# A change to a kernel

A Trainium2 kernel in Tile. Each change is traced through the code before it is run; then its result is given, and at the end why.

## The inputs

From the reference program:

~~~python
D_MODEL = 2048
BATCH = 1
SEQ = 256
DEPTH = 1
MIX_WIDTH = D_MODEL
HEAD_DIM = 128
ATTN_WIDTH = MIX_WIDTH // 2
ATTN_HEADS = ATTN_WIDTH // HEAD_DIM
POOL_WIDTH = MIX_WIDTH - ATTN_WIDTH
POOL_WINDOWS = (2, 4, 8, 16)
POOL_GROUPS = len(POOL_WINDOWS)
POOL_GROUP_WIDTH = POOL_WIDTH // POOL_GROUPS
IN_WIDTH = 3 * ATTN_WIDTH + POOL_WIDTH
MOBA_BLOCK = 256
MOBA_TOPK = 3
Q_CHUNK = 64
REL_BUCKETS = 32
REL_MAX_DIST = 1024
D_FF = 256 * ((8 * D_MODEL // 3 + 255) // 256)
CONV_WIDTH = 3
EPS = 1e-6
NEG = -1e30
kernel_name = 'hybrid_moba_pool_convffn'
_drawn_inputs = setup_inputs
def setup_inputs(seed: int = 0) -> dict:
    key = jax.random.key(seed)
    ks = jax.random.split(key, 16)
    f32 = jnp.float32
    nrm = lambda k, shape, s: jax.random.normal(k, shape, f32) * s
    return {
        'x': nrm(ks[0], (BATCH, SEQ, D_MODEL), 1.0),
        'attn_norm_g': 1.0 + nrm(ks[1], (DEPTH, D_MODEL), 0.02),
        'w_in': nrm(ks[2], (DEPTH, D_MODEL, IN_WIDTH), D_MODEL ** -0.5),
        'q_norm_g': 1.0 + nrm(ks[3], (DEPTH, HEAD_DIM), 0.02),
        'k_norm_g': 1.0 + nrm(ks[4], (DEPTH, HEAD_DIM), 0.02),
        'rel_bias': nrm(ks[5], (ATTN_HEADS, REL_BUCKETS), 0.5),
        'pool_w': nrm(ks[6], (DEPTH, POOL_GROUPS, POOL_GROUP_WIDTH, POOL_GROUP_WIDTH), POOL_GROUP_WIDTH ** -0.5),
        'pool_scale': 1.0 + nrm(ks[7], (DEPTH, POOL_WIDTH), 0.1),
        'w_out': nrm(ks[8], (DEPTH, MIX_WIDTH, D_MODEL), MIX_WIDTH ** -0.5),
        'ffn_norm_g': 1.0 + nrm(ks[9], (DEPTH, D_MODEL), 0.02),
        'w_up': nrm(ks[10], (DEPTH, D_MODEL, 2 * D_FF), D_MODEL ** -0.5),
        'conv_w': nrm(ks[11], (DEPTH, CONV_WIDTH, 2 * D_FF), CONV_WIDTH ** -0.5),
        'conv_b': nrm(ks[12], (DEPTH, 2 * D_FF), 0.01),
        'w_down': nrm(ks[13], (DEPTH, D_FF, D_MODEL), D_FF ** -0.5),
    }
def setup_inputs(seed=0):
    import zlib
    import numpy as np
    out = dict(_drawn_inputs(seed))
    spreads = {}
    factors = {'attn_norm_g': 4.403, 'q_norm_g': 8.0, 'k_norm_g': 8.0, 'ffn_norm_g': 4.177, 'conv_b': 8.0}
    for name, (base, spread) in spreads.items():
        noise = np.random.default_rng([zlib.crc32(name.encode()), seed]).standard_normal(out[name].shape)
        drawn = base * np.exp(spread * noise) if base else spread * noise
        out[name] = __import__('jax').numpy.asarray(drawn.astype(out[name].dtype))
    for name, factor in factors.items():
        out[name] = (out[name] * factor).astype(out[name].dtype)
    return out
~~~

## The kernel

This version passes the check below. Parts that the changes do not touch are left out, as marked.

~~~python
from contextlib import ExitStack
import numpy as np
import concourse.bass as bass
import concourse.tile as tile
from concourse import mybir
from concourse._compat import with_exitstack
F32 = mybir.dt.float32
F32R = mybir.dt.float32r
AF = mybir.ActivationFunctionType
OP = mybir.AluOpType
AX = mybir.AxisListType
P = 128
D = 2048
S = 256
NT = S // P
HD = 128
NH = 8
KT = D // P
DFF = 5632
NF = DFF // P
# ... lines 21 to 31 left out
C_FFN, C_PS, C_QG, C_KG, C_CW, C_CB = 0, 16, 24, 25, 26, 26 + 3 * 2 * NF
NPAR = C_CB + 2 * NF
OK = (0, 2, 4, 6, 12, 14, 8, 10)
V_TILES = [((k, 0), (k, 1)) for k in range(KT - 2)] + [((KT - 2, b), (KT - 1, b)) for b in range(2)]
THIRDS = ((0, 8), (8, 16), (16, 22))
MIXED = {8: ((0, 2, 3, 4, 5, 6), (0, 2, 3, 5, 6)), 6: ((0, 2, 3, 4), (0, 1, 2, 3))}
SETS = {8: ({2: 2, 4: 3, 5: 1, 6: 2}, {0: 3, 2: 2, 3: 1, 5: 0, 6: 1}), 6: ({2: 3, 4: 2}, {0: 1, 1: 3, 2: 0, 3: 1})}
STORED = ((0, 10, 0, 0, 0, 8), (0, 18, 0, 0, 2, 4), (0, 26, 0, 0, 4, 7), (0, 34, 0, 0, 6, 6), (0, 42, 0, 1, 0, 6), (0, 50, 0, 1, 2, 6), (1, 10, 1, 0, 0, 8), (1, 18, 1, 0, 2, 4), (1, 26, 1, 0, 4, 7), (1, 34, 1, 0, 6, 6), (1, 42, 1, 1, 0, 6), (1, 50, 1, 1, 2, 6), (2, 10, 2, 0, 0, 8), (2, 18, 2, 0, 2, 4), (2, 26, 2, 0, 4, 7), (2, 34, 2, 1, 1, 8))
HELD = (0, 4, 10)
KEPT = 12
HALVED = 2
TAIL = (10, 6)
# ... lines 44 to 51 stand in the diff
SUMS = 20
def cells(nq):
    free, out = {"c": [0, 2 * KEPT], "sx": [0, SUMS], "cl": [0, 2 * (KT - KEPT)]}, []
    for g in range(nq):
        js = SUMMED[nq]
        wants = [("hid", 3 if g < len(js) and all(js[g] in m for m in MIXED[nq]) else 4)]
# ... lines 58 to 63 left out
    assert all(tag != "cl" or nq == 8 and g >= 6 for g, parts in enumerate(out) for _, tag, _, _ in parts), out
# ... lines 65 to 73 left out
class Joined:
    def __init__(self, starts, *tiles):
        self.starts, self.tiles = starts, list(tiles)
# ... lines 77 to 85 left out
        self.tiles = tiles
# ... lines 87 to 89 left out
def layer(ctx: ExitStack, tc: tile.TileContext, xT, xtok, wts, par, rel_d, ident_d, icnt_d, out):
    nc = tc.nc
    ctx.enter_context(tc.manual_schedule())
    keep = ctx.enter_context(tc.tile_pool(name="keep", bufs=1))
    wpool = ctx.enter_context(tc.tile_pool(name="wpool", bufs=1))
    mm = ctx.enter_context(tc.tile_pool(name="mm", bufs=2, space=bass.MemoryType.PSUM))
# ... lines 96 to 98 left out
    early = ectx.enter_context(tc.tile_pool(name="early", bufs=1))
    def acc(name):
        return mm.tile([P, 2, 512], F32, name=name, tag="acc")
    def aux(name):
        return mm.tile([P, 2, 512], F32, name=name, tag="aux", bufs=1)
    def small(name):
        return sm.tile([P, 512], F32, name=name, tag="small")
    def smalls(name):
        return Banks(small(name), small(name))
    pv = keep.tile([P, NPAR], F32, name="pv")
    def col(c):
        return pv[:, c:c + 1]
    raws, wparts, shift, late = {}, {}, {}, {}
    seven, stored = {}, {}
    def raw_tile():
        return wpool.tile([P, CH], F32, name="raw", tag="raw", bufs=RAWS)
# ... lines 115 to 130 left out
    def whole(c, name):
        n, ring = rings[name]
        return ring[:, c % n * (CH + ROW) + shift.get(2 * c, 0):][:, :CH]
    held = {}
# ... lines 135 to 138 left out
        held[place] = u
        return whole(u // 2, name)[:, half * HALF:(half + 1) * HALF]
    def raw(u):
        return raws[u // 2][:, (u % 2) * HALF:(u % 2 + 1) * HALF]
    def split_piece(u, lo, n, w=None):
# ... lines 144 to 146 left out
        w = raw(u)[:, lo:lo + n] if w is None else w
        nc.scalar.activation(wh, w, AF.Copy)
        nc.vector.tensor_tensor(wl, w, wh.bitcast(F32), op=OP.subtract)
    by_halves = {2}
    def raw_of(u):
        return raw(u - 1 if u - 1 in seven else u + 1 if u in seven else u)
    def split_high(u):
        wparts[u] = wpart(u, "wh"),
        nc.scalar.activation(wparts[u][0], raw_of(u), AF.Copy)
# ... lines 156 to 183 left out
        w = late["early"] = keep.tile([P, CH], F32, name="w", tag="cl")
# ... lines 185 to 246 left out
    def k_tiles(name):
        return Joined(HELD, keep.tile([P, HELD[1], 2, S], F32R, name=name, tag="h"), k_part(name, 1), k_part(name, 2))
    def c_head(name):
        return keep.tile([P, KEPT, 2, S], F32R, name=name, tag="c")
    def c_tail(name):
        return keep.tile([P, KT - KEPT, 2, S], F32R, name=name, tag="cl")
    def c_tiles(name, tail):
        return Joined((0, KEPT), c_head(name), c_tail(tail))
    def k_part(name, i):
        return keep.tile([P, 6, 2, S], F32R, name=name, tag=f"h{i}")
    xh = k_tiles("xh")
    xboth = keep.tile([P, KEPT * 2 * S], F32, name="xboth", tag="c")
    xsq = keep.tile([P, 2, 4 * S], F32, name="xsq", tag="cl"), early.tile([P, 2, 4 * S], F32, name="xsq", tag="s0")
    ident = keep.tile([P, P], F32, name="ident")
    ones = keep.tile([P, P], F32, name="ones")
    G0 = (KT - 1) * S
    W0 = G0 + KT + S
    def xin(k):
        o = (k - 1) * S if k else G0 + KT
# ... lines 266 to 271 left out
    PAIRS = range(6, KT, 2)
    def x_high(k):
        nc.scalar.activation(xh[:, k, 0, :], xin(k), AF.Copy, scale=gain(k))
    def x_low(k):
        nc.vector.scalar_tensor_tensor(xh[:, k, 1, :], xin(k), gain(k),
                                       xh[:, k, 0, :].bitcast(F32), op0=OP.mult, op1=OP.subtract)
# ... lines 278 to 282 left out
    ps = small("ps_start")
# ... lines 284 to 296 left out
    nc.vector.tensor_scalar(xh[:, 0, 0, :], xin(0), gain(0), None, op0=OP.mult)
# ... lines 298 to 312 left out
    rel = early.tile([NH, 32], F32, name="rel")
    rsb = early.tile([NH, L], F32, name="rsb", tag="e", bufs=2)
    icnt = early.tile([P, 4, S], F32, name="icnt")
# ... lines 316 to 322 left out
    def bias_rows():
# ... lines 324 to 328 left out
        for b, ms in runs.items():
            nc.gpsimd.tensor_copy(rsb[:, ms[0]:ms[-1] + 1], rel[:, 31 - b:32 - b].to_broadcast([NH, len(ms)]))
        nc.gpsimd.dma_start(band, rsb[:, None, :].to_broadcast([NH, BAND, L]))
    def bias_tile(h0):
        t = early.tile([P, 4, S], F32, name="T", tag="T")
        for p0 in range(0, P, BAND):
            src = bass.AP(tensor=band.tensor, offset=band.offset + h0 * BAND * L + P - 1 - p0,
                          ap=[[L - 1, BAND], [BAND * L, 4], [1, S]])
            nc.gpsimd.dma_start(t[p0:p0 + BAND], src)
        return t
    def rsqrt(dst, t, n, pool, tag):
# ... lines 340 to 342 left out
        nc.scalar.activation(r, s, AF.Exp, scale=-0.5)
        nc.vector.tensor_tensor(s, r, r, op=OP.mult)
        nc.vector.scalar_tensor_tensor(s, s, -0.5, t, op0=OP.mult, op1=OP.mult)
        nc.vector.scalar_tensor_tensor(dst, s, 1.5, r, op0=OP.add, op1=OP.mult)
    def mean_sq(dst, ps):
        nc.vector.tensor_scalar(dst, ps, 1.0 / D, EPS, op0=OP.mult, op1=OP.add)
    st = {}
    few = keep.tile([P, ROW - 16], F32, name="few")
    qs = few[:, :1]
    e1 = keep.tile([P, NT], F32, name="e1")
    r1 = keep.tile([P, NT], F32, name="r1")
    rrow = keep.tile([P, S], F32, name="rrow", tag="rrow")
    xsum = early.tile([P, S], F32, name="xsum")
# ... lines 356 to 364 left out
    def stats1():
        ps = small("ps_row")
        nc.tensor.matmul(ps[:, :S], ones, xsum, start=True, stop=True)
        t = early.tile([P, S], F32, name="trow")
        mean_sq(t, ps[:, :S])
        t1 = early.tile([P, NT], F32, name="t1")
        d = early.tile([P, P], F32, name="diag")
        for h in range(NT):
            nc.vector.tensor_tensor_reduce(d, t[:, h * P:(h + 1) * P], ident, 1.0, 0.0, op0=OP.mult, op1=OP.add,
                                           accum_out=t1[:, h:h + 1])
        nc.vector.tensor_scalar(e1, t1, EPS, None, op0=OP.mult)
        rsqrt(r1, t1, NT, early, "n")
        nc.vector.tensor_scalar(qs, col(C_QG), HD ** -0.5, None, op0=OP.mult)
        st["trow"] = t
# ... lines 379 to 385 stand in the diff
        m = early.tile([P, NT * 4], F32, name="m", tag="m")
        nc.vector.tensor_reduce(m, sq, axis=AX.X, op=OP.add)
        for t in range(NT):
            nc.vector.tensor_scalar(m[:, t * 4:t * 4 + 4], m[:, t * 4:t * 4 + 4], 1.0 / HD,
# ... lines 390 to 400 stand in the diff
                nc.tensor.transpose(ps[:, o // 512, o % 512:o % 512 + P], n[:, t * 4 + h, :], ident)
        dst = early.tile([P, 4, S], F32, name=name, tag=name)
        nc.scalar.activation(dst, ps.rearrange("p a (h t) -> p (a h) t", t=S), AF.Copy, scale=gc)
        return dst
    hst = {}
    HALVES = ((0, slice(0, P)), (1, slice(P, L)))
    def scores(h, qT, kT, T):
        j = h % 4
        ps = small("ps_s")
        for t, s in HALVES:
            nc.tensor.matmul(ps[:, s], qT[:, j, t * P:(t + 1) * P], kT[:, j, :(t + 1) * P],
                             start=(t == 0), stop=True, skip_group_check=True)
        e = early.tile([P, L], F32, name="e", tag="e", bufs=2)
        mx = early.tile([P, 4], F32, name="mx", tag="mx", bufs=2)
        for t, s in HALVES:
            nc.vector.tensor_tensor_reduce(e[:, s], ps[:, s], T[:, j, (1 - t) * P:], 1.0, NEG, op0=OP.add, op1=OP.max,
                                           accum_out=mx[:, t:t + 1])
        nc.vector.tensor_scalar(mx[:, :2], mx[:, :2], -1.0, None, op0=OP.mult)
        for t, s in HALVES:
            nc.scalar.activation(e[:, s], e[:, s], AF.Exp, bias=mx[:, t:t + 1], accum_out=mx[:, 2 + t:3 + t])
        hst[h] = e, mx
    def normalise(h):
# ... lines 423 to 429 stand in the diff
        for b in range(3):
            nc.tensor.transpose(ps[:, b * P:(b + 1) * P], e[:, b * P:(b + 1) * P], ident)
        eT = early.tile([P, L], F32, name="eT", tag="eT", bufs=2)
        for t, s in ((0, slice(0, S)), (1, slice(S, L))):
            nc.scalar.activation(eT[:, s], ps[:, s], AF.Copy, scale=r1[:, t:t + 1])
        hst[h] = eT
    def head_out(h):
        eT = hst.pop(h)
        ps = aux("ps_av")[:, 0, :]
        hs = slice(h * HD, (h + 1) * HD)
        nc.tensor.matmul(ps[:, :S], v[:, 0, hs], eT[:, :S], start=True, stop=False, skip_group_check=True)
        nc.tensor.matmul(ps[:, P:S], v[:, 1, hs], eT[:, S:L], start=False, stop=True, skip_group_check=True)
        if "cat" not in st:
            st["cat"] = c_tiles("cat", "cat")
        cat = st["cat"]
        nc.scalar.activation(cat[:, h, 0, :], ps[:, :S], AF.Copy)
        nc.vector.tensor_tensor(cat[:, h, 1, :], ps[:, :S], cat[:, h, 0, :].bitcast(F32), op=OP.subtract)
    PAD = 16
    pa = [early.tile([P, 2, PAD + S], F32, name=f"pa{i}") for i in range(3)]
# ... lines 449 to 452 left out
    def halves_high(dst, ps):
        for m in each(ps):
            nc.scalar.activation(dst[:, m, :], ps[:, m, S:], AF.Copy)
# ... lines 456 to 461 left out
    def pool_window(ps, g):
        s = early.tile([P, 2, S], F32, name="pst", tag=("sq", "hn")[g % 2])
        eng = nc.gpsimd if g else nc.vector
        add_halves(s, ps)
        eng.tensor_tensor(pa[0][:, :, PAD:], s, rrow[:, None, :].to_broadcast([P, 2, S]), op=OP.mult)
# ... lines 467 to 471 left out
        eng.tensor_tensor(s, cur[:, :, PAD:], icnt[:, g:g + 1, :].to_broadcast([P, 2, S]), op=OP.mult)
        eng.tensor_tensor(s, s, pa[0][:, :, PAD:], op=OP.subtract)
        st["win", g] = s
    def pool_mixed(g):
        s = st.pop(("win", g))
        c = slice(8 + 2 * g, 10 + 2 * g)
        nc.scalar.activation(st["cat"][:, c, 0, :], s, AF.Copy)
        nc.vector.tensor_tensor(st["cat"][:, c, 1, :], s, st["cat"][:, c, 0, :].bitcast(F32), op=OP.subtract)
    def pool_half(u, g0):
        wh, wl = wparts.pop(u)
        cat = st["cat"]
        for i in range(2):
            g = g0 - i
            if g == 1:
                ps = [small("ps_pool")[:, :S] for m in range(2)]
            else:
                t = (aux if g == 2 else acc)("ps_pool")
# ... lines 489 to 493 left out
            st["pool", i] = ps
        for i in range(2):
            g, ps = g0 - i, st.pop(("pool", i))
            parts = [(8 + 2 * g + m, ps[m], col(C_PS + 2 * g + m)) for m in range(2)]
            for k, src, gc in parts:
                nc.scalar.activation(cat[:, k, 0, :], src, AF.Copy, scale=gc)
            for k, src, gc in parts:
                nc.vector.scalar_tensor_tensor(cat[:, k, 1, :], src, gc, cat[:, k, 0, :].bitcast(F32),
                                               op0=OP.mult, op1=OP.subtract)
    pending, now = {}, [0]
    XK, XT = range(0, KT, 4), range(0, KT, 2)
    steps, hooks = [], []
    def tok_block(act, ks, post, alloc=acc):
        box, runs = {}, []
        for i, k0 in enumerate(ks):
            def run(u, i=i, k0=k0):
                if i == 0:
                    box["ps"] = alloc("ps_tok")
                last = i == len(ks) - 1
                tok_half(u, act(), k0, box["ps"], i == 0, last)
                if last:
                    post(box["ps"])
            runs.append([run])
        return runs
    def v_blocks():
        box, runs = {}, []
# ... lines 520 to 526 stand in the diff
                    if k == KT - 1:
                        v_evac(box["ps"][b], b)
            runs.append([run])
        return runs
    def feat_block(act, post, alloc=acc):
        box, runs = {}, []
        for i, k0 in enumerate(XK):
            def run(u, i=i, k0=k0):
                if i == 0:
                    box["ps"] = alloc("ps_feat")
                feat_half(u, act(), k0, box["ps"], i == 0, i == 3)
                if i == 3:
                    post(box["ps"])
# ... lines 540 to 542 left out
    def after(u, f):
        hooks.append((u, f))
    def seven_tiles(pool, i):
        s = pool.tile([P, 3072], F32R, name=f"s{i}", tag={2: "h2", 3: "h1"}.get(i, f"s{i}"))
# ... lines 547 to 549 left out
        late["s"][0] = seven_tiles(late["pool"], 0)
    def open_temps(down):
        if "ctx" in late:
            late["ctx"].close()
        late["ctx"] = ExitStack()
        late["temps"] = late["ctx"].enter_context(tc.tile_pool(name="temps", bufs=1))
# ... lines 556 to 565 stand in the diff
        late["pool"] = pool
        late["x2"] = pool.tile([P, NT, D], F32, name="x2")
        nc.sync.dma_start(late["x2"], xtok)
        sx = late["sums_of"] = pool.tile([P, SUMS, 2, P], F32R, name="sx")
        late["sx"] = [sx[:, 4 * i:4 * i + 4] for i in range(len(OUT_MIXED))]
        late["s"] = [seven_tiles(pool, 0), None, None, None]
        open_temps(False)
        late["ss"] = few[:, 8:16].rearrange("p (t b) -> p t b", t=NT)
    def add_to_x2(ps, b, t, c=slice(0, 512)):
# ... lines 575 to 577 left out
    def residual(ps, b):
        for t in range(NT):
# ... lines 580 to 585 left out
    def x2_T(b):
# ... lines 587 to 589 left out
        ps = (smalls if b else aux)("ps_x2T")
        for f in range(4):
            for t in range(NT):
# ... lines 593 to 596 left out
        for f in range(4):
            k = 4 * b + f
            nc.scalar.activation(dst[:, k, 0, :], x2T[f], AF.Copy, scale=col(C_FFN + k))
        for f in range(4):
            k = 4 * b + f
            nc.vector.scalar_tensor_tensor(dst[:, k, 1, :], x2T[f], col(C_FFN + k),
                                           dst[:, k, 0, :].bitcast(F32), op0=OP.mult, op1=OP.subtract)
    def stats2():
        ms, r = few[:, 16:16 + NT], few[:, 20:20 + NT]
        nc.vector.tensor_reduce(ms, late["ss"], axis=AX.X, op=OP.add)
        mean_sq(ms, ms)
        rsqrt(r, ms, NT, None, "n2")
        late["dg"] = late["temps"].tile([P, NT, P], F32, name="dg", tag="fs", bufs=2)
        for t in range(NT):
            nc.vector.tensor_scalar(late["dg"][:, t, :], ident, r[:, t:t + 1], None, op0=OP.mult)
    def more_sets():
        for i in (2, 3):
            late["s"][i] = seven_tiles(keep, i)
# ... lines 615 to 621 left out
    def row2():
        late["rrow"] = keep.tile([P, S], F32, name="rrow2", tag="rrow")
        ps = small("ps_row")
# ... lines 625 to 631 left out
    def conv(ps, f0_, which, then):
        pool = late["temps"]
        u = pool.tile([P, 2, S], F32, name="fs", tag="fs", bufs=2)
        cw = [[col(C_CW + i * 2 * NF + f0_ + m) for i in range(3)] for m in range(2)]
        made = []
        halves_high(u, ps)
        def scaled():
            halves_low(u, ps)
            nc.vector.tensor_tensor(u, u, late["rrow"][:, None, :].to_broadcast([P, 2, S]), op=OP.mult)
        def taps():
# ... lines 642 to 650 left out
            for m in range(2):
                nc.scalar.activation(y[:, m, :], u[:, m, :], AF.Identity, scale=cw[m][2], bias=col(C_CB + f0_ + m))
                nc.scalar.activation(a[:, m, :], u[:, m, :], AF.Copy, scale=cw[m][1])
            for m in range(2):
                nc.scalar.activation(u[:, m, :], u[:, m, :], AF.Copy, scale=cw[m][0])
            made.extend((y, a))
        def added():
            y = made[0]
            for d, a in enumerate((made[1], u), 1):
# ... lines 660 to 669 left out
    def value(ps, g, j):
        if j == 0:
            late["hid"], late["sx"] = [], []
            late["cells"] = {"c": keep.tile([P, 2 * KEPT, 2, P], F32R, name="hid", tag="c"), "sx": late["sums_of"]}
        mixed = j in late["mixed"]
        for kind, tag, c, n in CELLS[late["nq"]][j]:
            if tag not in late["cells"]:
                late["cells"][tag] = keep.tile([P, 2 * (KT - KEPT), 2, P], F32R, name="hid", tag=tag)
            late[kind].append(late["cells"][tag][:, c:c + n])
        hid = late["hid"][j]
        n = hid.shape[1]
        def then(y):
            nc.vector.tensor_tensor(y, y, late["gate"], op=OP.mult)
            if mixed:
                token_sums(y)
            cells = y.rearrange("p k (t n) -> p (k t) n", n=P)[:, :n]
            later(1, lambda: nc.scalar.activation(hid[:, :, 0, :], cells, AF.Copy))
            later(2, lambda: nc.vector.tensor_tensor(hid[:, :, 1, :], cells, hid[:, :, 0, :].bitcast(F32),
                                                     op=OP.subtract))
            if mixed:
                later(2, lambda: sums_split(j, part=0))
                later(3, lambda: sums_split(j, part=1))
        conv(ps, NF + 2 * g, 1, then)
    def token_sums(y, s=None):
        eng = nc.gpsimd if "mixed" in late else nc.vector
# ... lines 695 to 697 left out
        for n, (a, b, op) in enumerate(((a21, a22, OP.add), (s[:, 0, :], a11, OP.subtract), (a11, a21, OP.subtract),
                                        (a12, s[:, 1, :], OP.subtract))):
            eng.tensor_tensor(s[:, n, :], a, b, op=op)
    def sums_split(i, s=None, part=None):
        sx, s = late["sx"], late["sums"] if s is None else s
        if part != 1:
            nc.scalar.activation(sx[i][:, :, 0, :], s, AF.Copy)
        if part != 0:
            nc.vector.tensor_tensor(sx[i][:, :, 1, :], s, sx[i][:, :, 0, :].bitcast(F32), op=OP.subtract)
# ... lines 707 to 713 stand in the diff
    def mixed_sums(k):
        cat = st["cat"].bitcast(F32)
        y = late["temps"].tile([P, 2, S], F32, name="fs", tag="fs", bufs=2)
        nc.vector.tensor_tensor(y, cat[:, k:k + 2, 0, :], cat[:, k:k + 2, 1, :], op=OP.add)
        token_sums(y)
    def triple(ps, act, w, first, last, skip=False):
        for n, (a, i) in enumerate(((0, 0), (1, 0), (0, 1))):
            nc.tensor.matmul(ps, act[a], w[i], start=(first and n == 0), stop=(last and n == 2), skip_group_check=skip)
    def down_pair(bp, nq, final, kind="down"):
        box, runs = {}, []
        mixed, sets, summed = MIXED[nq][bp], SETS[nq][bp], SUMMED[nq]
        order = ORDER[nq]
        mixer, heads = kind == "mixer", kind == "heads"
# ... lines 727 to 733 stand in the diff
        def hid(j, h, t):
            k = order[j]
            if kind == "down":
                return [late["hid"][k][:, 2 * (1 - h) + t, a, :] for a in range(2)]
            act = xh if heads else st["cat"]
            return [act[:, k + 1 - h, a, t * P:(t + 1) * P] for a in range(2)]
        def sums(i, n):
            return [late["sx"][i][:, n, a, :] for a in range(2)]
        def bank(t, b):
            return box["tok"][t][:, b, :]
# ... lines 744 to 754 stand in the diff
                t13, (s1, s4) = wparts.pop(u + 1), late["s"][seven[u]]
                triple(box["p5"], sums(i, 0), part(t13, 0), first, last)
                triple(box["p7"], sums(i, 2), part(t13, 1), first, last)
                triple(box["aux"][:, 0, :], hid(j, 0, 0), s1, first, last)
                triple(box["aux"][:, 1, :], sums(i, 1), part(s4, 0), first, last)
            else:
                b2, s4 = wparts.pop(u - 1), late["s"][seven[u - 1]][1]
                triple(bank(0, 1), sums(i, 3), part(b2, 0), j == 0, False, end)
                triple(bank(0, 0), hid(j, 1, 0), part(b2, 1), j == 0, False, end)
                triple(bank(1, 0), hid(j, 1, 1), part(s4, 1), j == 0, False, end)
        def quad(u, j, h):
            w = wparts.pop(u)
            closes = j == nq - 1 and h == 1
# ... lines 768 to 780 stand in the diff
            nc.vector.tensor_tensor(x2, src, x2, op=OP.add)
            return lambda: nc.sync.dma_start(out[:, t, cols_], x2)
        def last_quad(us, j):
            ws = [wparts.pop(u) for u in us]
            full = slice(0, 512)
            add_out(1, 1, full, bank(1, 1))
            ends = [small("ps_end")[:, :256] for _ in range(2)]
            pieces = [(t, b, full, bank(t, b), False) for t, b in ((0, 0), (0, 1), (1, 0))]
            pieces += [(1, 1, slice(256 * i, 256 * i + 256), ends[i], True) for i in range(2)]
            for t, b, c, ps, first in pieces:
                for h, w in enumerate(ws):
                    w = [p[:, c] for p in part(w, b if h == 0 else 1 - b)]
                    for n, (a, i) in enumerate(((0, 0), (1, 0), (0, 1))):
                        nc.tensor.matmul(ps, hid(j, h, t)[a], w[i], start=(first and h == 0 and n == 0),
                                         stop=(h == 1 and n == 2), skip_group_check=True)
                if t or b:
                    stores = [add_out(t, i, c, bank(t, i)) for i in range(2)] if t == 0 else [add_out(t, b, c, ps)]
# ... lines 798 to 801 left out
        def add_part(n):
            x2 = late["x2"][:, :, 1024 * bp:1024 * (bp + 1)]
            pa_, p7 = box["aux"], box["p7"]
            if apart and n < 4:
                if n == 0:
                    box["st"] = keep.tile([P, 2, 1024], F32, name="st", tag="h")
                    s = box["st"][:, 0, :]
                    nc.scalar.activation(s[:, :512], pa_[:, 0, :], AF.Copy)
                    nc.vector.tensor_tensor(s[:, 512:], pa_[:, 1, :], s[:, :512], op=OP.add)
                    add_by_dma(x2[:, 0, :], s)
                elif n == 1:
                    s = box["st"][:, 1, :512]
                    nc.vector.tensor_tensor(s, p7, box["st"][:, 0, 512:], op=OP.add)
                    for b in range(2):
                        add_by_dma(x2[:, 1, 512 * b:512 * (b + 1)], s)
            elif n in (0, 2):
                if n and behind:
                    s = box["st"][:, 512:1024]
                else:
                    s = late["pool"].tile([P, 4, P], F32, name="s", tag="s").rearrange("p a n -> p (a n)")
                    nc.scalar.activation(s, p7 if n else pa_[:, 0, :], AF.Copy)
# ... lines 823 to 825 left out
            elif n == 3:
                x = x2[:, 1, :].rearrange("p (b n) -> p b n", n=512)
                nc.vector.tensor_tensor(x, pa_[:, 1:2, :].to_broadcast([P, 2, 512]), x, op=OP.add)
            else:
                x, p5 = x2[:, :, 512:], box["st"][:, :512] if behind else box["p5"]
                nc.vector.tensor_tensor(x, p5[:, None, :].to_broadcast([P, 2, 512]), x, op=OP.add)
        def new_st():
            box["st"] = late["pool"].tile([P, 3072], F32, name="st", tag="s0")
        def save_parts():
            new_st()
            for i, p in enumerate((box["p5"], box["p7"])):
                nc.scalar.activation(box["st"][:, 512 * i:512 * i + 512], p, AF.Copy)
# ... lines 838 to 844 stand in the diff
            elif n == 1:
                k, q = box["raw"]
# ... lines 847 to 856 stand in the diff
                return
            x2 = late["x2"][:, :, 1024 * bp:1024 * (bp + 1)]
            for t in range(NT):
                if mixer:
                    nc.vector.tensor_tensor(x2[:, t, :], box["tok"][t].rearrange("p b n -> p (b n)"), x2[:, t, :],
                                            op=OP.add)
                    continue
                if apart:
                    if t == 0:
                        box["st"] = keep.tile([P, 2, 1024], F32, name="st", tag="cl")
                    st_ = box["st"][:, t, :]
                else:
                    if t == 0 and not behind:
                        new_st()
                    st_ = box["st"][:, 1024 * (t + 1):1024 * (t + 2)]
                nc.scalar.activation(st_, box["tok"][t].rearrange("p b n -> p (b n)"), AF.Copy)
                add_by_dma(x2[:, t, :], st_)
            if apart:
                for t in range(NT):
                    nc.gpsimd.dma_start(out[:, t, 1024 * bp:1024 * (bp + 1)], x2[:, t, :])
            elif not mixer and not behind:
                new_set()
        end = final and bp == 1
        apart = final and bp == 0
        behind = kind == "down" and bp == 1 and not final
        for j in range(nq):
            for h in range(2):
                at = 2 * j + h
                def run(u, j=j, h=h, at=at):
                    if j in mixed:
                        quad_sums(u, j, h)
                    elif end and j == nq - 1:
# ... lines 889 to 892 left out
                run.seven = sets.get(j, 0) if j in mixed and h == 0 else None
                acts = [run]
                if behind and at == s_end + 1:
                    acts.append(save_parts)
                for i, n in enumerate(() if behind else range(2) if heads else (4, 0, 1) if apart else (4, 0, 1, 2, 3) if mixer else range(5)):
                    if at == s_end + 1 + (i * (rest - 1) // 5 if end else 0):
                        acts.append(lambda n=n: (head_parts if heads else add_part)(n))
                        run.adds = not end
                if at == 2 * nq - 1 and not end:
                    acts.append(lambda: close(0))
                    run.closes = True
                    run.adds = True
                runs.append(acts)
        if behind:
            for n, u in enumerate((3, 4, 6, 6, 7)):
                after(len(steps) + 2 * nq + u, lambda n=n: add_part(n))
            after(len(steps) + 2 * nq + 8, new_set)
        return runs
# ... lines 911 to 924 stand in the diff
        after(len(steps) + (2 if g else 0), lambda g=g: pool_mixed(g))
    assert AHEAD not in PAIRS
    for a, u in enumerate((2, 4, 7, 10)):
        after(u, lambda a=a: square(a))
    after(5, lambda: add_squares(0, squares(1, 0, 4 * S), 4 * S))
    after(8, lambda: add_squares(0, squares(2, 0, 4 * S), 4 * S))
    after(11, lambda: (add_squares(0, squares(3, 0, 4 * S), 4 * S), add_squares(0, squares(0, 2 * S, 4 * S), 2 * S),
                       nc.vector.tensor_tensor(xsum, squares(0, 0, S), squares(0, S, 2 * S), op=OP.add), head_sums()))
    after(10, load_consts)
    after(18, stats1)
    after(44, lambda: rsqrt(rrow, st["trow"], S, early, "w"))
# ... lines 936 to 956 stand in the diff
        if b == 0:
            steps.insert(o0 + 2, [lambda u: pool_half(u, 3)])
            steps.insert(o0 + 5, [lambda u: pool_half(u, 1)])
    after(o0 + 3, open_late)
    after(o0 + 11, lambda: x2_T(0))
    for i, j in enumerate(OUT_MIXED):
        after(o0 + 6 + 2 * i, lambda j=j: mixed_sums(OUT_ORDER[j]))
        after(o0 + 7 + 2 * i, lambda i=i: sums_split(i))
    after(len(steps) - 1, lambda: open_temps(True))
    steps += down_pair(1, 8, False, "mixer")
    f0 = len(steps)
# ... lines 968 to 970 left out
    after(f0 - 1, lambda: [square_sum(b, t) for t in range(NT) for b in (2, 3)])
# ... lines 972 to 977 left out
    for n, (g0, g1) in enumerate(THIRDS):
        nq = g1 - g0
        third.append((len(steps), nq))
        after(len(steps), lambda nq=g1 - g0: late.update(mixed=range(len(SUMMED[nq])), nq=nq))
        for g in range(g0, g1):
            one = feat_block(lambda: late["h"], lambda ps, g=g: gate(ps, g),
                             acc if g > g0 else smalls if n else aux)
            two = feat_block(lambda: late["h"], lambda ps, g=g, j=g - g0: value(ps, g, j))
            steps += one + two if g else [step for both in zip(one, two) for step in both]
        steps[-1][0].adds = True
        after(len(steps) + 4, lambda: open_temps(True))
        after(len(steps), more_sets)
        for bp in range(2):
            steps += down_pair(bp, nq, n == len(THIRDS) - 1)
        if n < len(THIRDS) - 1:
            for i in range(2):
                after(len(steps) - TAIL[i], lambda i=i: tail_load(i + 1))
        after(len(steps) - 1, lambda n=n: open_temps(False) if n < len(THIRDS) - 1 else late["ctx"].close())
    for n, at, m, b, j, ahead in STORED:
        at += third[n][0]
        u0, nq = third[m]
        u = u0 + 8 * nq + b * 2 * nq + 2 * j
        after(at - 1, lambda: both(late["s"][0][0], late["early"][:, :512], low=False))
        after(at, early_sums)
        after(at + 2, lambda: last_sums(late["early"], late["t13"]))
        after(at + 3, lambda: both(late["s"][0][1], late["early"][:, 1024:], low=False))
        after(at + 4, lambda: only_low(late["s"][0][1], late["early"][:, 1024:]))
        after(at + 1, lambda c=u // 2: early_store(c, 0))
        after(at + 5, lambda c=u // 2: early_store(c, 1))
        after(u - ahead, lambda c=u // 2, i=SETS[nq][b].get(j, 0): load_set(c, i))
    for n, at, m, b, j, ahead in STORED:
        u0, nq = third[m]
        after(third[n][0] + at - 4, lambda c=(u0 + 8 * nq + b * 2 * nq + 2 * j) // 2: early_load(c))
    for u, f in hooks:
        steps[u].append(f)
    n = len(steps)
    assert n == 2 * wts.shape[0], (n, wts.shape)
    shift.update((u, getattr(steps[u][0], "shift", 0)) for u in range(n))
    seven.update((u, i) for u, i in ((u, getattr(steps[u][0], "seven", None)) for u in range(n)) if i is not None)
    def has(u, what):
        return u < n and getattr(steps[u][0], what, False)
    def step(u):
        now[0] = u
        run, *acts = steps[u]
# ... lines 1022 to 1024 left out
    for u in range(n):
# ... lines 1026 to 1029 left out
        sums = u in seven or u - 1 in seven or (ahead - 1 in seven and has(u, "closes")) or has(u, "adds")
# ... lines 1031 to 1050 left out
def chunks(w_in, pool_w, w_out, w_up, w_down):
    def tok(w, c0, ks):
        return [w[k * P:(k + 2) * P, c0:c0 + 512].reshape(2, P, 512).transpose(1, 0, 2).reshape(P, HALF) for k in ks]
    def feat(w, c0, ks=range(0, KT, 4)):
        return [w[k * P:(k + 4) * P, c0:c0 + 256].reshape(4, P, 256).transpose(1, 0, 2).reshape(P, HALF) for k in ks]
    def halves(w, c0, ks):
        both = []
        for k in ks:
            top, low = (w[i * P:(i + 1) * P, c0:c0 + 1024] for i in (k + 1, k))
            both += [top, np.concatenate([low[:, 512:], low[:, :512]], axis=1)]
        return both
# ... lines 1062 to 1070 stand in the diff
    pw = feat(pool_w[::-1].reshape(4 * 256, 256), 0, (0, 4))
    out += [*o[:2], pw[0], *o[2:4], pw[1], *o[4:]]
    out += tok(w_out, 512, OK)
    out += halves(w_out, 1024, OUT_ORDER)
    for g0, g1 in THIRDS:
        for g in range(g0, g1):
            one, two = feat(w_up, 256 * g), feat(w_up, DFF + 256 * g)
            out += one + two if g else [w for both in zip(one, two) for w in both]
        for c0 in range(0, D, 1024):
            out += halves(w_down, c0, [2 * (g0 + g) for g in ORDER[g1 - g0]])
    return np.stack([np.concatenate(out[i:i + 2], axis=1) for i in range(0, len(out), 2)])
def kernel(x, attn_norm_g, w_in, q_norm_g, k_norm_g, rel_bias, pool_w, pool_scale,
# ... lines 1083 to 1085 left out
    x, w_in, pool_w, w_out, w_up, w_down = (np.asarray(a)[0] for a in (x, w_in, pool_w, w_out, w_up, w_down))
    def cols(a):
        a = np.asarray(a)[0]
        return a.reshape(-1, P).T
    par = np.concatenate([cols(ffn_norm_g), cols(pool_scale), cols(q_norm_g),
                          cols(k_norm_g), cols(conv_w), cols(conv_b)], axis=1)
    icnt = np.zeros((P, 4, S), np.float32)
    for g, w in enumerate(WINDOWS):
        icnt[:, g, :] = np.float32(1.0) / np.minimum(np.arange(S) + 1, w).astype(np.float32)
    tokens = x.T.reshape(KT, P, S)
    arrays = {
        "xT": np.concatenate([*tokens[1:], cols(attn_norm_g), tokens[0], w_in[:P, 2048:2560]], axis=1),
        "xtok": x.reshape(NT, P, D).transpose(1, 0, 2),
        "wts": chunks(w_in, pool_w, w_out, w_up, w_down),
        "par": par,
        "rel": np.asarray(rel_bias)[:, ::-1],
        "ident": np.eye(P, dtype=np.float32),
        "icnt": icnt,
    }
    arrays = {f"in_{k}": np.ascontiguousarray(a) for k, a in arrays.items()}
# ... lines 1106 to 1108 left out
    out = nc.dram_tensor("out", (P, NT, D), F32, kind="ExternalOutput").ap()
# ... lines 1110 to 1112 left out
    return np.ascontiguousarray(r.results[0]["out"].transpose(1, 0, 2)).reshape(1, S, D)
~~~

## The check

Each version is built for the chip and then run in the instruction-level simulator with its race detector on. The run must end, and the outputs must be finite and agree with the reference within bounds. A version can fail by a data race, a semaphore race, a deadlock, NaN or inf, wrong values, a read of memory that it has not written, or a refusal by the build. The simulator fills memory that was never written with NaN and refuses most reads of bytes that still belong to an earlier tile. Tile gives a tile its slot at its first write; tiles of one tag take their slots in the order in which the code first writes them, while other ready work may be reordered; a deadlock over slots is found when the kernel is built.

## Change 1, to the kernel above

~~~diff
--- before.py
+++ after.py
@@ -44,8 +44,9 @@
 SUMMED = {n: sorted(set(a + b)) for n, (a, b) in MIXED.items()}
 OUT_MIXED = (1, 2, 4, 5)
 OUT_SETS = {2: 1, 5: 1}
-HEADS_MIXED = (3, 5, 6)
-HEADS_SETS = {3: 1, 6: 1}
+HEADS_MIXED = (3, 5, 6), (3, 4)
+HEADS_SETS = {3: 1, 6: 1}, {3: 1, 4: 0}
+HEADS_ORDER = range(0, KT, 2), (0, 2, 4, 6, 10, 8, 12, 14)
 OUT_ORDER = (12, 14, 0, 2, 8, 4, 6, 10)
 ORDER = {n: [js.index(j) if j in js else len(js) + j - sum(i < j for i in js) for j in range(n)]
          for n, js in SUMMED.items()}
@@ -379,7 +380,7 @@
     v = early.tile([P, NT, NH * HD], F32, name="v")
     def v_evac(ps, b):
         nc.scalar.activation(v[:, :, b * 512:(b + 1) * 512], ps, AF.Copy)
-    def head_norm(ps, name, pool=early, tag="hn"):
+    def head_norm(ps):
         sq = early.tile([P, NT * 4, HD], F32, name="sq", tag="sq")
         psv = ps.rearrange("p t (h d) -> p (t h) d", d=HD)
         nc.scalar.activation(sq, psv, AF.Square)
@@ -390,11 +391,9 @@
                                     e1[:, t:t + 1], op0=OP.mult, op1=OP.add)
         r = early.tile([P, NT * 4], F32, name="hr", tag="hr")
         rsqrt(r, m, NT * 4, early, "h")
-        n = pool.tile([P, NT * 4, HD], F32, name=name, tag=tag)
-        nc.vector.tensor_tensor(n, psv, r[:, :, None].to_broadcast([P, NT * 4, HD]), op=OP.mult)
-        return n
-    def head_T(n, gc, name):
-        ps = acc("ps_T")
+        nc.vector.tensor_tensor(psv, psv, r[:, :, None].to_broadcast([P, NT * 4, HD]), op=OP.mult)
+        return psv
+    def head_T(n, gc, name, ps):
         for h in range(4):
             for t in range(NT):
                 o = h * S + t * P
@@ -423,7 +422,7 @@
         e, mx = hst[h]
         nc.vector.reciprocal(mx[:, 2:4], mx[:, 2:4])
         for t, s in HALVES:
-            nc.vector.tensor_scalar(e[:, s], e[:, s], mx[:, 2 + t:3 + t], None, op0=OP.mult)
+            nc.scalar.activation(e[:, s], e[:, s], AF.Copy, scale=mx[:, 2 + t:3 + t])
     def probs_T(h):
         e = hst[h][0]
         ps = small("ps_eT")
@@ -520,7 +519,7 @@
         for i, tiles in enumerate(V_TILES):
             def run(u, i=i, tiles=tiles):
                 if i == 0:
-                    box["ps"] = [acc("ps_v") for b in range(2)]
+                    box["ps"] = [acc("ps_v") for b in range(2)][::-1]
                 w = wparts.pop(u)
                 for j, (k, b) in enumerate(tiles):
                     tok_tile([p[:, j * 512:(j + 1) * 512] for p in w], xh, k, box["ps"][b], k == 0, k == KT - 1)
@@ -556,10 +555,10 @@
         if down:
             late["s"][1] = seven_tiles(late["temps"], 1)
     def open_heads():
-        hs = keep.tile([P, 3 + len(HEADS_MIXED), 1024], F32R, name="hs", tag="c")
+        hs = keep.tile([P, 3 + len(HEADS_MIXED[0]), 1024], F32R, name="hs", tag="c")
         late["s"] = [seven_tiles(early, 0), [[hs[:, 0, :512], hs[:, 0, 512:]], [hs[:, 1, :], hs[:, 2, :]]]]
         late["sx"] = [hs[:, 3 + i, :].rearrange("p (n a t) -> p n a t", n=4, a=2)
-                      for i in range(len(HEADS_MIXED))]
+                      for i in range(len(HEADS_MIXED[0]))]
     def open_late():
         ectx.close()
         pool = ctx.enter_context(tc.tile_pool(name="late", bufs=1))
@@ -707,7 +706,7 @@
     def head_sums():
         hn, sq = early.tile([P, 2, 4, P], F32, name="s", tag="hn"), early.tile([P, 4, P], F32, name="s", tag="sq")
         late["heads"] = hn[:, 0], hn[:, 1], sq
-        for j, s in zip(HEADS_MIXED, late["heads"]):
+        for j, s in zip(HEADS_MIXED[0], late["heads"]):
             for k in (2 * j, 2 * j + 1):
                 nc.scalar.activation(xin(k), xin(k), AF.Copy, scale=gain(k))
             token_sums(xboth[:, (2 * j - 1) * S:(2 * j + 1) * S].rearrange("p (k n) -> p k n", n=S), s)
@@ -727,7 +726,8 @@
         if mixer:
             mixed, sets, summed, order = OUT_MIXED, OUT_SETS, OUT_MIXED, OUT_ORDER
         if heads:
-            mixed, sets, summed, order = HEADS_MIXED, HEADS_SETS, HEADS_MIXED, XT
+            mixed, sets, order = HEADS_MIXED[bp], HEADS_SETS[bp], HEADS_ORDER[bp]
+            summed = mixed
         normal = next(j for j in range(nq) if j not in mixed) if mixed[0] == 0 else None
         s_end = 2 * mixed[-1] + 1
         rest = 2 * nq - 1 - s_end
@@ -744,11 +744,17 @@
         def part(w, c):
             return [p[:, 512 * c:512 * (c + 1)] for p in w]
         def banks():
+            if heads and bp == 0:
+                box["aux"] = acc("ps_p")
             box["tok"] = [(aux if heads and t == 0 else acc)("ps_down") for t in range(NT)]
+            if heads and bp:
+                st["ps"] = box["aux"] = acc("ps_p")
         def quad_sums(u, j, h):
             first, last, i = j == mixed[0], j == mixed[-1], summed.index(j)
             if first and h == 0:
-                box["aux"], box["p5"], box["p7"] = (acc if heads else aux)("ps_p"), small("ps_p5"), small("ps_p7")
+                if "aux" not in box:
+                    box["aux"] = (acc if heads else aux)("ps_p")
+                box["p5"], box["p7"] = small("ps_p5"), small("ps_p7")
             if j == 0 and h == 0:
                 banks()
             if h == 0:
@@ -768,13 +774,17 @@
             fresh = h == 0 and j == 0
             if fresh:
                 banks()
-            for n, (a, i) in enumerate(((0, 0), (1, 0), (0, 1))):
-                for t in range(NT):
-                    for b in range(2):
-                        nc.tensor.matmul(bank(t, b), hid(j, h, t)[a], part(w, b if h == 0 else 1 - b)[i],
-                                         start=(n == 0 and h == 0 and (fresh or j == normal and t == b == 1)),
-                                         stop=(closes and n == 2),
-                                         skip_group_check=end)
+            passes = list(enumerate(((0, 0), (1, 0), (0, 1))))
+            if heads and (fresh or closes):
+                turns = [(p, t) for t in ((1, 0) if bp else (0, 1)) for p in passes]
+            else:
+                turns = [(p, t) for p in passes for t in range(NT)]
+            for (n, (a, i)), t in turns:
+                for b in range(2):
+                    nc.tensor.matmul(bank(t, b), hid(j, h, t)[a], part(w, b if h == 0 else 1 - b)[i],
+                                     start=(n == 0 and h == 0 and (fresh or j == normal and t == b == 1)),
+                                     stop=(closes and n == 2),
+                                     skip_group_check=end)
         def add_out(t, b, c, src):
             cols_ = slice((2 * bp + b) * 512 + c.start, (2 * bp + b) * 512 + c.stop)
             x2 = late["x2"][:, t, cols_]
@@ -838,7 +848,11 @@
         def head_parts(n):
             pa_, p5, p7 = box["aux"], box["p5"], box["p7"]
             if n == 0:
-                box["raw"] = k, q = [early.tile([P, NT, 512], F32, name=t + "raw", tag=t + "T") for t in "kq"]
+                if bp:
+                    r = early.tile([P, 2, NT, 512], F32, name="kqraw", tag="s0")
+                    box["raw"] = k, q = r[:, 0], r[:, 1]
+                else:
+                    box["raw"] = k, q = [early.tile([P, NT, 512], F32, name=t + "raw", tag=t + "T") for t in "kq"]
                 nc.scalar.activation(k[:, 0, :], pa_[:, 0, :], AF.Copy)
                 nc.vector.tensor_tensor(q[:, 0, :], pa_[:, 1, :], k[:, 0, :], op=OP.add)
                 nc.vector.tensor_tensor(k[:, 1, :], p7, q[:, 0, :], op=OP.add)
@@ -847,10 +861,10 @@
                 nc.vector.tensor_tensor(q[:, 1, :], p5, k[:, 1, :], op=OP.add)
                 nc.vector.tensor_tensor(q[:, 0, :], p5, q[:, 0, :], op=OP.add)
         def heads_end():
-            for b, raw_ in enumerate(box["raw"]):
-                for t in range(NT):
+            for t in (1, 0) if bp else (0, 1):
+                for b, raw_ in enumerate(box["raw"]):
                     nc.vector.tensor_tensor(raw_[:, t, :], bank(t, b), raw_[:, t, :], op=OP.add)
-            st["k", 0], st["qraw"] = head_norm(box["raw"][0], "kn"), box["raw"][1]
+            st["k", bp], st["q", bp] = box["raw"]
         def close(u):
             if heads:
                 heads_end()
@@ -911,14 +925,11 @@
     steps += v_blocks()
     h0 = len(steps)
     after(12, open_heads)
-    st["k", 0, "end"] = st["q", 0, "end"] = h0 + 15
-    for i in range(len(HEADS_MIXED)):
+    for i in range(len(HEADS_MIXED[0])):
         after(12 + i, lambda i=i: sums_split(i, late["heads"][i], 0))
         after(13 + i, lambda i=i: sums_split(i, late["heads"][i], 1))
-    steps += down_pair(0, 8, False, "heads")
-    for nm in ("k", "q"):
-        st[nm, 1, "end"] = len(steps) + 7
-        steps += tok_block(lambda: xh, XT, lambda ps, nm=nm: st.__setitem__((nm, 1), head_norm(ps, nm + "n")))
+    for b in range(2):
+        steps += down_pair(b, 8, False, "heads")
     pool0 = len(steps)
     for g in (3, 2, 1, 0):
         steps += feat_block(lambda: xh, lambda ps, g=g: pool_window(ps, g))
@@ -936,21 +947,23 @@
     after(15, load_late)
     after(24, bias_rows)
     after(28, lambda: st.__setitem__(("T", 0), bias_tile(0)))
+    def heads_T(nm, b):
+        st[nm + "T", b] = head_T(st[nm, b], qs if nm == "q" else col(C_KG), nm + "T", acc("ps_T") if b else st["ps"])
     for b in range(2):
-        for nm, gc in (("k", col(C_KG)), ("q", qs)):
-            after(st[nm, b, "end"] + {("k", 0): 3, ("q", 0): 6, ("k", 1): 5}.get((nm, b), 2), lambda nm=nm, b=b, gc=gc: st.__setitem__(
-                (nm + "T", b), head_T(st[nm, b], gc, nm + "T")))
-        at = st["q", b, "end"] + (3 if b else 7)
-        if b == 0:
-            after(at - 6, lambda: st.__setitem__(("q", 0), head_norm(st["qraw"], "qn", keep, "c")))
+        e = h0 + 16 * b + 15
+        kT, qT, at, apart = ((11, 12, 13, 2), (3, 4, 5, 2))[b]
+        for nm, n in zip("kq", ((6, 8), (1, 2))[b]):
+            after(e + n, lambda nm=nm, b=b: st.__setitem__((nm, b), head_norm(st[nm, b])))
+        after(e + kT, lambda b=b: heads_T("k", b))
+        after(e + qT, lambda b=b: heads_T("q", b))
         for j in range(4):
-            h, u = 4 * b + j, at + 2 * j
+            h, u = 4 * b + j, e + at + apart * j
             after(u, lambda h=h, b=b: scores(h, st["qT", b], st["kT", b], st["T", b]))
             after(u + 1, lambda h=h: normalise(h))
             after(u + 3, lambda h=h: probs_T(h))
             after(u + 5, lambda h=h: head_out(h))
         if b == 0:
-            after(at + 7, lambda: st.__setitem__(("T", 1), bias_tile(4)))
+            after(e + at + 3 * apart + 1, lambda: st.__setitem__(("T", 1), bias_tile(4)))
     o0 = len(steps)
     for b in range(2):
         steps += tok_block(lambda: st["cat"], OK, lambda ps, b=b: residual(ps, b), smalls if b else acc)
@@ -1062,9 +1075,8 @@
     out = []
     for tiles in V_TILES:
         out.append(np.concatenate([w_in[k * P:(k + 1) * P, 2048 + 512 * b:2560 + 512 * b] for k, b in tiles], axis=1))
-    out += halves(np.concatenate([w_in[:, 1024:1536], w_in[:, :512]], axis=1), 0, range(0, KT, 2))
-    for c0 in (1536, 512):
-        out += tok(w_in, c0, range(0, KT, 2))
+    for c0, ks in zip((0, 512), HEADS_ORDER):
+        out += halves(np.concatenate([w_in[:, 1024 + c0:1536 + c0], w_in[:, c0:c0 + 512]], axis=1), 0, ks)
     for g in (3, 2, 1, 0):
         out += feat(w_in, 3072 + 256 * g)
     o = tok(w_out, 0, OK)
~~~

### Trace

1. Hunks in order.
- Constants: `HEADS_MIXED`, `HEADS_SETS` and `HEADS_ORDER` become pairs indexed by `bp`.
- `head_norm` scales in place and returns the view. `head_T` takes its PSUM tile as an argument.
- `normalise` moves from VectorE to ScalarE.
- `v_blocks` reverses the two acc tiles.
- `open_heads` and `head_sums` use `HEADS_MIXED[0]`.
- `down_pair` takes per-`bp` tables. `banks()` makes `box["aux"]`, and for `bp` 1 shares it as `st["ps"]`.
- `quad` reorders its passes on the fresh and closing trips.
- `head_parts` puts the `bp` 1 raws in early tag s0. `heads_end` reorders and stores `st["k", bp]` and `st["q", bp]`.
- Two `tok_block`s become a second `down_pair`. The hooks are rescheduled and `chunks` repacks the weights.

2. Counts. `V_TILES` has 14 + 2 = 16 entries, so h0 = 16. The first pair is steps h0..h0+15. The removed blocks had 8 + 8 steps and the new pair has 16, h0+16..h0+31, so pool0 = h0+32 as before and o0 = h0+48. In `chunks`, 16 + 8 + 8 halves become 16 + 16. The assertion `n == 2 * wts.shape[0]` keeps its balance, and both pairs start at an even step.

3. Do the weights match the activations in pair 1? `halves` emits row tile k+1, then k with its 512-column halves swapped. `hid` takes `act[:, k + 1 - h]`, and `quad` uses `part(w, b if h == 0 else 1 - b)`. Columns are K at `1024 + c0`, then Q at `c0`, so bank b=0 is K and b=1 is Q, as `box["raw"] = k, q` expects. For `c0` = 512 these are heads 4 to 7.

4. Are the stored sums the right ones? In pair 0, j = 3, 5, 6 under `range(0, KT, 2)` gives k = 6, 10, 12, so `late["sx"][0..2]` hold these. In pair 1, j = 3, 4 under (0,2,4,6,10,8,12,14) gives k = 6, 10. `summed.index(j)` is 0 and 1, so the sums agree. The order is a permutation of all eight pairs.

5. Accumulation flags in the reordered `quad`. On the fresh trip each bank's first matmul has n = 0, h = 0, hence start, whichever t comes first. A bank occurs once per (n, t), so the start still precedes its n = 1, 2 passes. `normal` is None for both pairs because `mixed[0]` is 3. On the closing trip j = 7, h = 1 is unmixed in both, and stop falls on n = 2. The Trainium skill's PSUM page says `first_mm` clears a whole bank's bits; each group here owns a bank.

6. Acc slots (two) and aux (one). `box["ps"]` reversed still gives each b its own tile, evacuated at steps 14 and 15. In pair 0, `tok[1]` is first written at h0 and `ps_p` at j = 3 (h0+6), filling the two acc slots. `ps_p` is read by `head_parts` at `s_end + 1` = 14, that is h0+14. At h0+15 `heads_end` reads t = 0 (aux), then t = 1. Pair 1 opens at h0+16 with t = 1 first, into the slot that `ps_p` left, then t = 0 in aux. Pair 1's `ps_p` is first written at h0+22, after the old `tok[1]` was read. No wait points forward.

7. `st["ps"]` shared with `box["aux"]`: can transposes overwrite partial sums? In pair 1 `s_end` = 9, so `head_parts(0)` and `(1)` run at h0+26 as acts of the step. `heads_T("k", 0)` is at e+11 = h0+26 too, but hooks are appended by `steps[u].append(f)`, behind those acts. The reads of `pa_` therefore precede the transposes, and Tile orders that reuse. The q transposes at h0+27 reuse the tile after the ScalarE copy into kT. Shape [P, 2, 512] covers o up to 896 + 128.

8. In-place `head_norm`. For b = 0 the raws stand in tags kT and qT. `head_norm` runs at h0+21 and h0+23, after `heads_end` at h0+15. Square reads `psv` before the multiply writes it, with equal in and out addresses. `head_T` then writes `dst` under the same tag, with one buffer: would it wait for itself? Its first write is the activation after the eight transposes, the raw's last readers, so the slot is free then.

9. Pair 1 raws in s0. [P, 2, 2, 512] F32 is 8 KiB, below the 12 KiB of `seven_tiles`. Set 0 in early is last used by j = 4, steps h0+24 and h0+25; the raw's first write is h0+26. `r[:, 0]` has t step 512, so `(t h)` merges. Where `close` returns for heads is left out.

10. Reuse of kT, qT and T by b = 1. For b = 0 `scores(3)` is at e+13+6 = h0+34. `heads_T("k", 1)` is at h0+31+3 = h0+34 as well: which is first? The b = 0 loop registers first, so `scores(3)` is issued before the kT rewrite. qT follows at h0+35. `bias_tile(4)` is at h0+35, and `scores(4)` at h0+36 finds qT, kT and T all set. `scores(0)` at h0+28 comes after qT at h0+27.

11. Other PSUM during attention. Smalls p5 and p7 are read by h0+26, before `ps_s` at h0+28. Aux is released at h0+31, before `ps_av` at h0+33. Acc order from h0+32: pool g=3, ps_T k (h0+34), ps_T q (h0+35), pool g=2 (h0+36). Each has a slot already evacuated or evacuated by earlier code.

12. Rings e, mx and eT. Heads are two steps apart, including 34 to 36 across b. `probs_T` reads e at u+3, before the third e at u+4. `head_out` at u+5 is registered for head h before `probs_T` of h+1 at the same step, and eT has two buffers anyway.

13. Tag c: hs is last read by set 1 and `late["sx"]`, at h0+25 at the latest. cat is first written at `head_out(0)`, h0+33, and the removed "qn" leaves no reader. `pool_mixed` comes after the first pool block, later than cat. The last `head_out` is h0+47, before `open_late` closes early at o0+3.

14. `normalise` on ScalarE: Copy with a [P,1] SBUF scale is legal, since scale takes pointer operands. The reciprocal on VectorE to ScalarE is a dependency Tile synchronises.

15. Weighing. The riskiest new access is the transposes into the PSUM tile holding the product sums; the order acts, then hooks, at h0+26 closes it. Next is kT at h0+34, closed by registration order. The left-out splitting loop (lines 1026 to 1050) remains unread, but it is keyed by `seven`, which the new runs set. No fault was found; the forecast is a pass.

Verdict before the run: it passes the check (chance of passing: 82 in 100).

### Result

The version passed the check.

## Why change 1 passed

A near version deadlocked:

~~~text
DeadlockException: Deadlock detected!
Tile T_1260 (needed by I-1261, InstDMACopy from kernel.py::338) is waiting for a slot of tag 'T' (without tag= or offset=, a tile's tag is its name) of pool 'early' (bufs=1); all of that tag's slots are held by T_721.
Tile ps_p_888 (needed by I-897, InstMatmult from kernel.py::720) is waiting for a slot of tag 'acc' of pool 'mm' (bufs=2); all of that tag's slots are held by ps_down_809, ps_p_482.
Tile raw_939 (needed by I-940, InstDMACopy from kernel.py::128) is waiting for a slot of tag 'raw' (without tag= or offset=, a tile's tag is its name) of pool 'wpool' (bufs=4); all of that tag's slots are held by raw_762, raw_806, raw_860, raw_905.
[cut]
~~~

From that version to this one (the hunks that bear on the fault; one other is left out):

~~~diff
--- before.py
+++ after.py
@@ -45,7 +45,7 @@
 OUT_MIXED = (1, 2, 4, 5)
 OUT_SETS = {2: 1, 5: 1}
-HEADS_MIXED = (3, 5, 6), (2, 3, 5)
-HEADS_SETS = {3: 1, 6: 1}, {2: 1, 3: 0, 5: 1}
-HEADS_ORDER = range(0, KT, 2), (0, 2, 6, 10, 4, 12, 8, 14)
+HEADS_MIXED = (3, 5, 6), (3, 4)
+HEADS_SETS = {3: 1, 6: 1}, {3: 1, 4: 0}
+HEADS_ORDER = range(0, KT, 2), (0, 2, 4, 6, 10, 8, 12, 14)
 OUT_ORDER = (12, 14, 0, 2, 8, 4, 6, 10)
 ORDER = {n: [js.index(j) if j in js else len(js) + j - sum(i < j for i in js) for j in range(n)]
@@ -748,4 +748,6 @@
                 box["aux"] = acc("ps_p")
             box["tok"] = [(aux if heads and t == 0 else acc)("ps_down") for t in range(NT)]
+            if heads and bp:
+                st["ps"] = box["aux"] = acc("ps_p")
         def quad_sums(u, j, h):
             first, last, i = j == mixed[0], j == mixed[-1], summed.index(j)
@@ -863,6 +865,5 @@
                 for b, raw_ in enumerate(box["raw"]):
                     nc.vector.tensor_tensor(raw_[:, t, :], bank(t, b), raw_[:, t, :], op=OP.add)
-            st["k", bp], st["q", bp] = head_norm(box["raw"][0]), box["raw"][1]
-            st["ps", bp] = box["aux"]
+            st["k", bp], st["q", bp] = box["raw"]
         def close(u):
             if heads:
@@ -948,9 +949,10 @@
     after(28, lambda: st.__setitem__(("T", 0), bias_tile(0)))
     def heads_T(nm, b):
-        st[nm + "T", b] = head_T(st[nm, b], qs if nm == "q" else col(C_KG), nm + "T", acc("ps_T") if b else st["ps", 0])
+        st[nm + "T", b] = head_T(st[nm, b], qs if nm == "q" else col(C_KG), nm + "T", acc("ps_T") if b else st["ps"])
     for b in range(2):
         e = h0 + 16 * b + 15
-        kT, qT, at, apart = ((8, 9, 11, 2), (2, 5, 7, 2))[b]
-        after(e + 1, lambda b=b: st.__setitem__(("q", b), head_norm(st["q", b])))
+        kT, qT, at, apart = ((11, 12, 13, 2), (3, 4, 5, 2))[b]
+        for nm, n in zip("kq", ((6, 8), (1, 2))[b]):
+            after(e + n, lambda nm=nm, b=b: st.__setitem__((nm, b), head_norm(st[nm, b])))
         after(e + kT, lambda b=b: heads_T("k", b))
         after(e + qT, lambda b=b: heads_T("q", b))
~~~

The weak point is how long pair 0's sum tile `ps_p` keeps one of the two `acc` slots. Here its last readers are `head_parts` at h0+14. Pair 1's `tok[1]` can take that slot at h0+16, and pair 1's `ps_p` takes the other at h0+22, after `heads_end` at h0+15 has read the old `tok[1]`. The k and q transposes go into pair 1's own tile through `st["ps"] = box["aux"] = acc("ps_p")`, at h0+26 and h0+27, after the reads in `head_parts` at h0+26.

The near version had `st["ps", bp] = box["aux"]` and `st["ps", 0]`, so pair 0's tile stayed live for transposes at e+8 = h0+23 and e+9 = h0+24. With `(2, 3, 5)`, pair 1's `ps_p` was first written at h0+16+4 = h0+20. The message shows `ps_p_888` waiting, with `acc` held by `ps_down_809` and `ps_p_482`, likely pair 1's `tok[1]` and pair 0's sums. The transposes that would free `ps_p_482` stood behind that matmul on the same engine. The waits of `T_1260` and `raw_939` are likely consequences.

The rule, from the check's statement and the message: a tile takes its slot at first write, and a slot stays held until its tile's last use.

On a chip. No chip run of this version is shown, and a pass in the simulator leaves that open.

The trace in hindsight. The forecast was right. Steps 6 and 7 decided it: step 6 follows the `acc` slots to "No wait points forward", and step 7 puts the `head_parts` reads ahead of the transposes at h0+26. The numbers recount: h0 = 16, `s_end` 13 and 9, `scores(3)` at h0+34, `scores(4)` at h0+36.

Step 9 is false in "Where `close` returns for heads is left out": the `return` is printed below the diff's `heads_end()`.

The pass settles the reuse of `kT` at h0+34 and of tag `s0` for this checker. Step 11 leans on the left-out `sm` pool, and step 15 leaves the splitting loop unread. How the near version's other two waits chain was not run separately.

To carry over. When a PSUM tile is given a second, later use, list the first writes of its tag between the two uses: with every slot held by a tile whose last use stands behind that write, a first write that the same engine must pass before reaching the second use deadlocks the build.
